# Hybrid block of pooling, convolution and stick-breaking attention with gated merge

A Trainium2 kernel in Tile, and a series of changes to it. Each change is traced through the code, then its result is given.

The kernel normalises 1024 tokens, transposes them into high and low F32R parts `hh` and `hl`, and multiplies these with split weights streamed by `next_w`. Stick-breaking attention runs first, with `logits`, `transposes` and `values` staggered by `LAG` and projection blocks filling the Tensor engine between them. The pooling, convolution and gate projections then use quadrant products with seven multiplications per pair, and branch results pass through DRAM tiles until the merge, the output projection and the post-norm with residual. ScalarE makes the high parts and the sigmoids, while the Vector engine and GpSimd do subtractions and elementwise work. Tile orders reads and writes by their order in the code and hands each tag its slots in order of first write.

## The inputs

The reference program's inputs, by name, type and shape:

~~~text
x: float32 [1, 1024, 1024]
pre_norm_g: float32 [1, 1024]
w_in: float32 [1, 1024, 8192]
pool_w: float32 [1, 4, 128, 128]
pool_scale: float32 [1, 512]
conv_w: float32 [1, 3, 512]
conv_b: float32 [1, 512]
w_branch: float32 [1, 3, 512, 1024]
w_out: float32 [1, 1024, 1024]
post_norm_g: float32 [1, 1024]
~~~

## The kernel

This version passes the check below.

~~~python
from contextlib import ExitStack
import concourse.bass as bass
import concourse.tile as tile
from concourse import mybir
from concourse.masks import make_identity
from concourse._compat import with_exitstack
F32 = mybir.dt.float32
F32R = mybir.dt.float32r
AF = mybir.ActivationFunctionType
ALU = mybir.AluOpType
PSUM = bass.MemoryType.PSUM
P = 128
D = 1024
S = 1024
KB = D // P
HALF = 512
BW = 512
NB = BW // P
EPS = 1e-6
MASKED = -2.0 ** 60
WINDOWS = (2, 4, 8, 16)
PAD = 16
(POOL_V, POOL_G, CONV_X, CONV_GB, CONV_GC, CONV_G, SB_Q, SB_K, SB_V, SB_G, MERGE) = (4 * i for i in range(11))
HALVES = (slice(0, HALF), slice(HALF, S))
TOP, BOT = slice(0, 64), slice(64, P)
def f32(ap):
    return ap.bitcast(F32)
@with_exitstack
def hybrid_block_kernel(ctx, tc, x, g_pre, w_in, pool_w, pool_scale, conv_w, conv_b, w_branch, w_out, g_post, out):
    nc = tc.nc
    op = lambda name, bufs, **kw: ctx.enter_context(tc.tile_pool(name=name, bufs=bufs, **kw))
    const = op("const", 1)
    ps_g = op("ps_g", 3, space=PSUM)
    wraw = op("wraw", 3, side="right")
    wsp = op("wsp", 3)
    bigp = op("big", KB)
    def h_tiles(name):
        return [[bigp.tile([P, 4, HALF], F32R, tag="big", name=f"{name}{kh}_{t}") for t in range(2)] for kh in range(2)]
    hh, hl = h_tiles("hh"), h_tiles("hl")
    def block_halves(blocks):
        return [w_in[b, kh] for b in blocks for kh in range(2)]
    order = []
    for blocks in ([SB_K, SB_V], [SB_V + 1, SB_K + 1, SB_Q + 1], [SB_V + 2, SB_K + 2, SB_Q + 2],
                   [SB_G, SB_V + 3, SB_K + 3, SB_Q + 3], [SB_G + 1, SB_G + 2, SB_G + 3]):
        order += block_halves(blocks)
    ready = []
    def split(raw, hi, lo, eng):
        nc.scalar.copy(hi, raw)
        eng.tensor_tensor(out=lo, in0=raw, in1=f32(hi), op=ALU.subtract)
    def weight(raw, eng):
        hi = wsp.tile([P, HALF], F32R, tag="hi", name="w_hi")
        lo = wsp.tile([P, HALF], F32R, tag="lo", name="w_lo")
        split(raw, hi, lo, eng)
        return hi, lo
    def loaded(src, eng):
        raw = wraw.tile([P, HALF], F32, tag="raw", name="w_raw")
        nc.sync.dma_start(raw, src)
        return weight(raw, eng)
    def stationary():
        for n, src in enumerate(order):
            yield loaded(src, nc.vector if n < 4 else nc.gpsimd)
        first = plan[0][1]
        for kh in range(2):
            yield loaded(w_in[first[0], kh], nc.gpsimd)
        for d in range(KB):
            yield loaded(w_branch[2 * KB + d], nc.vector)
        for what, n in plan:
            if what == "branch":
                yield loaded(w_branch[n], nc.gpsimd)
            else:
                yield from pair_parts(n, n is first)
    source = stationary()
    def next_w(ahead=2):
        while len(ready) < 1 + ahead:
            got = next(source, None)
            if got is None:
                break
            ready.append(got)
        return ready.pop(0)
    plan = [("pair", (POOL_G + g, POOL_V + g)) for g in range(NB)]
    for c in range(NB):
        plan += [("pair", (CONV_X + c, CONV_GC + c)), ("pair", (CONV_GB + c, CONV_G + c))]
    for b in (2, 0, 1):
        for d in range(0, KB, 2):
            plan.append(("pair", (MERGE + b * KB + d, MERGE + b * KB + d + 1)))
            if b == 0 or b == 1 and d < 4:
                plan += [("branch", b * KB + d), ("branch", b * KB + d + 1)]
    plan += [("branch", KB + d) for d in range(4, KB)]
    held = {}
    def pair_parts(pair, first):
        a = {}
        for key, n, kh in (("11", pair[0], 0), ("21", pair[1], 0), ("22", pair[1], 1), ("12", pair[0], 1)):
            a[key] = held["raw"].tile([P, HALF], F32, tag="raw", name="s_raw")
            nc.sync.dma_start(a[key], w_in[n, kh])
        def total(a, b, how):
            o = held["sum"].tile([P, HALF], F32, tag="s", name="s")
            nc.vector.tensor_tensor(out=o, in0=a, in1=b, op=how)
            return o
        if not first:
            yield weight(a["11"], nc.gpsimd)
        s1 = total(a["21"], a["22"], ALU.add)
        s2 = total(s1, a["11"], ALU.subtract)
        yield weight(s2, nc.vector if first else nc.gpsimd)
        if not first:
            yield weight(a["12"], nc.gpsimd)
        yield weight(total(a["11"], a["21"], ALU.subtract), nc.gpsimd)
        yield weight(s1, nc.gpsimd)
        yield weight(a["22"], nc.gpsimd)
        yield weight(total(a["12"], s2, ALU.subtract), nc.gpsimd)
    expo = const.tile([P, 4], F32, name="expo")
    nc.gpsimd.memset(expo, -0.5)
    warm = const.tile([P, 1], F32, name="warm")
    nc.scalar.activation(warm, expo[:, 0:1], AF.Sigmoid)
    ident = const.tile([P, P], F32, name="ident")
    make_identity(nc, ident)
    ones = const.tile([P, 1], F32, name="ones")
    nc.gpsimd.memset(ones, 1.0)
    zeros = const.tile([P, 1], mybir.dt.bfloat16, name="zeros")
    ident_r = const.tile([P, P], F32R, name="ident_r")
    mask_r = const.tile([P, P], F32R, name="mask_r")
    pscale_sb = const.tile([P, NB], F32, name="pscale_sb")
    convw_sb = const.tile([P, NB, 3], F32, name="convw_sb")
    convb_sb = const.tile([P, NB], F32, name="convb_sb")
    rcnt = const.tile([P, 4, PAD], F32, name="rcnt")
    cnt = const.tile([P, PAD], F32, name="cnt")
    def load_small():
        nc.vector.memset(zeros, 0.0)
        nc.scalar.copy(ident_r, ident)
        future = wraw.tile([P, HALF], F32, tag="raw", name="future")[:, 0:P]
        nc.vector.memset(future, 0.0)
        nc.gpsimd.affine_select(out=future, in_=future, pattern=[[-1, P]], compare_op=ALU.is_gt, fill=MASKED, base=0,
                                channel_multiplier=1)
        nc.scalar.copy(mask_r, future)
        nc.sync.dma_start(pscale_sb, pool_scale)
        nc.sync.dma_start(convw_sb, conv_w)
        nc.sync.dma_start(convb_sb, conv_b)
        for t in range(PAD):
            nc.gpsimd.memset(cnt[:, t:t + 1], float(t + 1))
        for gi, w in enumerate(WINDOWS):
            nc.vector.tensor_scalar(out=rcnt[:, gi, :], in0=cnt, scalar1=float(w), scalar2=None, op0=ALU.min)
            nc.vector.reciprocal(out=rcnt[:, gi, :], in_=rcnt[:, gi, :])
    def half_block(ps, ws, t):
        n = 0
        for k in range(KB):
            hi, lo = ws[k // 4]
            a = slice(k % 4 * P, (k % 4 + 1) * P)
            for l, r in ((hi, hh), (hi, hl), (lo, hh)):
                nc.tensor.matmul(ps, l[:, a], r[k // 4][t][:, k % 4, :], start=(n == 0), stop=(n == 3 * KB - 1))
                n += 1
            yield k
    def block(post):
        ws = [next_w(), next_w()]
        for t in range(2):
            ps = ps_g.tile([P, HALF], F32, tag="g", name="g_ps")
            for k in half_block(ps, ws, t):
                if k == KB - 1:
                    post(t, ps)
                yield
    def run(gen):
        for _ in gen:
            pass
    def evict(o, ps, t):
        if t == 0:
            nc.scalar.copy(o, ps)
        else:
            nc.vector.tensor_copy(o, ps)
    def copy_into(o):
        return lambda t, ps: evict(o[:, HALVES[t]], ps, t)
    y_sb = []
    ysb_stack = ExitStack()
    ysb_pool = ysb_stack.enter_context(tc.tile_pool(name="ysb", bufs=4, side="right"))
    qk_stack = ExitStack()
    qkp = qk_stack.enter_context(tc.tile_pool(name="qk", bufs=3))
    def tmp_tile():
        return qkp.tile([P, S], F32, tag="tmp", name="tmp", bufs=2)
    ops = {}
    def part(tag, name, **kw):
        return qkp.tile([P, S], F32R, tag=tag, name=name, **kw)
    def sub(o, a, b):
        nc.vector.tensor_tensor(out=o, in0=a, in1=f32(b), op=ALU.subtract)
    def k_parts(p):
        def post(t, ps):
            ts = HALVES[t]
            if t == 0:
                ops["k", p] = [(part("k", "khi"), part("kl", "klo", bufs=3)) for _ in range(2)]
            for side, other, (hi, lo) in zip((TOP, BOT), (BOT, TOP), ops["k", p]):
                nc.scalar.copy(hi[side, ts], ps[side, :])
                sub(lo[side, ts], ps[side, :], hi[side, ts])
                nc.scalar.copy(hi[other, ts], ps[side, :])
                nc.scalar.copy(lo[other, ts], f32(lo[side, ts]))
        return post
    def q_parts(p):
        def post(t, ps):
            ts = HALVES[t]
            if t == 0:
                ops["q", p] = [part("q", "qa"), part("q", "qb")]
            for side, other, q in zip((TOP, BOT), (BOT, TOP), ops["q", p]):
                nc.scalar.copy(q[side, ts], ps[side, :])
                sub(q[other, ts], ps[side, :], q[side, ts])
        return post
    with tc.tile_pool(name="xp", bufs=1) as xp, tc.tile_pool(name="ps_s", bufs=2, space=PSUM) as ps_s:
        g_bc = xp.tile([P, D], F32, tag="g", name="g_bc")
        nc.scalar.dma_start(g_bc, g_pre.broadcast_to([P, D]))
        xns = []
        def normed(i):
            xt = xp.tile([P, D], F32, tag="xt", name="xt", bufs=8)
            nc.sync.dma_start(xt, x[i * P:(i + 1) * P, :])
            junk = xp.tile([P, D], F32, tag="junk", name="junk")
            ssq = xp.tile([P, 1], F32, tag="ssq", name="ssq", bufs=4)
            nc.scalar.activation(junk, xt, AF.Square, accum_out=ssq)
            var = xp.tile([P, 1], F32, tag="var", name="var", bufs=4)
            nc.vector.tensor_scalar(out=var, in0=ssq, scalar1=1.0 / D, scalar2=EPS, op0=ALU.mult, op1=ALU.add)
            r = xp.tile([P, 1], F32, tag="rstd", name="rstd", bufs=4)
            nc.gpsimd.tensor_tensor(out=r, in0=var, in1=expo[:, 0:1], op=ALU.pow)
            nc.vector.scalar_tensor_tensor(out=xt, in0=xt, scalar=r, in1=g_bc, op0=ALU.mult, op1=ALU.mult)
            xns.append(xt)
        def transposed(i):
            ts = slice(i % 4 * P, (i % 4 + 1) * P)
            for kh in range(2):
                tp = ps_s.tile([P, 4, P], F32, tag="xtp", name="xtp", bufs=4)
                for j in range(4):
                    k = 4 * kh + j
                    nc.tensor.transpose(tp[:, j, :], xns[i][:, k * P:(k + 1) * P], ident)
                hi, lo = hh[kh][i // 4][:, :, ts], hl[kh][i // 4][:, :, ts]
                nc.scalar.copy(hi, tp)
                nc.vector.tensor_tensor(out=lo, in0=tp, in1=f32(hi), op=ALU.subtract)
        for i in range(4):
            normed(i)
        first_w = [next_w(0), next_w(0)]
        for i in range(4):
            transposed(i)
        for i in range(4, 8):
            normed(i)
        q_w = qkp.tile([P, 2, S], F32R, tag="vc", name="q_w", bufs=1)
        second_w = []
        for kh, ks in enumerate(HALVES):
            raw = wraw.tile([P, HALF], F32, tag="raw", name="w_raw")
            nc.sync.dma_start(raw, w_in[SB_Q, kh])
            split(raw, q_w[:, 0, ks], q_w[:, 1, ks], nc.gpsimd)
            second_w.append((q_w[:, 0, ks], q_w[:, 1, ks]))
        blocks = list(zip((first_w, second_w), (k_parts(0), q_parts(0))))
        for t in range(2):
            for ws, post in blocks:
                ps = ps_g.tile([P, HALF], F32, tag="g", name="g_ps")
                run(half_block(ps, ws, t))
                if t == 0 and post is blocks[0][1]:
                    for i in range(4, 8):
                        transposed(i)
                post(t, ps)
    load_small()
    def silu_block(s):
        def post(t, ps):
            nc.scalar.activation(s[:, HALVES[t]], ps, AF.Sigmoid)
            nc.vector.tensor_tensor(out=s[:, HALVES[t]], in0=ps, in1=s[:, HALVES[t]], op=ALU.mult)
        return block(post)
    with tc.tile_pool(name="wt", bufs=3) as wtp, \
            tc.tile_pool(name="au", bufs=3) as au, tc.tile_pool(name="ps_z", bufs=2, space=PSUM) as ps_z, \
            tc.tile_pool(name="ps_w", bufs=2, space=PSUM) as ps_w, \
            tc.tile_pool(name="ps_o", bufs=1, space=PSUM) as ps_o:
        def k_block(p):
            yield from block(k_parts(p))
        def q_block(p):
            yield from block(q_parts(p))
        def v_block(p):
            t = tmp_tile()
            yield from block(copy_into(t))
            ops["vt", p] = t
            if p == 0:
                v_split(0)
        def v_split(p):
            t = ops["vt", p]
            vc = qkp.tile([P, KB, 2, P], F32R, tag="vc", name="vc", bufs=1)
            for b in range(2):
                tp = ps_w.tile([P, 4, 2, 64], F32, tag="tp", name="tp")
                for j in range(4):
                    tok = (4 * b + j) * P
                    nc.tensor.transpose(tp[:, j].rearrange("p a b -> p (a b)"), t[:, tok:tok + P], ident)
                js = slice(4 * b, 4 * b + 4)
                for s in range(2):
                    h_at, l_at = (TOP, BOT) if s == 0 else (BOT, TOP)
                    nc.scalar.copy(vc[:, js, s, h_at], tp[:, :, s, :])
                    sub(vc[:, js, s, l_at], tp[:, :, s, :], vc[:, js, s, h_at])
            ops["v", p] = vc
        def g_block(p):
            s = tmp_tile()
            yield from silu_block(s)
            ops["g", p] = s
            if p < 3:
                nc.gpsimd.tensor_tensor(out=y_sb[p], in0=y_sb[p], in1=s, op=ALU.mult)
        def fillers(p):
            gens = ([v_block(0), v_block(1), k_block(1), q_block(1)], [v_block(2), k_block(2), q_block(2)],
                    [g_block(0), v_block(3), k_block(3), q_block(3)], [g_block(1), g_block(2), g_block(3)])[p]
            for g in gens:
                yield from g
        def logits(p, s, i):
            n = (i + 1) * P
            q = ops["q", p][s]
            k, kl = ops["k", p][s]
            qs = slice(i * P, n)
            sp = au.tile([P, S], F32, tag="sp", name="sp", bufs=4)
            sn = au.tile([P, S], F32, tag="sn", name="sn", bufs=2)
            mid = (i + 1) // 2 * P if n > HALF else 0
            for c0, c1 in ((mid, n), (0, mid)):
                if c0 == c1:
                    continue
                w = c1 - c0
                z = ps_z.tile([P, HALF], F32, tag="z", name="z")
                nc.tensor.matmul(z[:, :w], q[:, qs], k[:, c0:c1], start=True, stop=False)
                if c1 == n:
                    nc.tensor.matmul(z[:, w - P:w], ident_r, mask_r, start=False, stop=False)
                nc.tensor.matmul(z[:, :w], q[:, qs], kl[:, c0:c1], start=False, stop=True)
                nc.scalar.activation(sn[:, c0:c1], z[:, :w], AF.Sigmoid, scale=-0.125)
                nc.scalar.activation(sp[:, c0:c1], z[:, :w], AF.Sigmoid, scale=0.125)
            rev = sn[:, 0:n][:, ::-1]
            nc.vector.tensor_tensor_scan(out=rev, data0=rev, data1=zeros.to_broadcast([P, n]), initial=1.0, op0=ALU.mult,
                                         op1=ALU.max)
            nc.gpsimd.tensor_tensor(out=sp[:, 0:n - 1], in0=sp[:, 0:n - 1], in1=sn[:, 1:n], op=ALU.mult)
            ops["w", p, s, i] = sp
        def transposes(p, s, i):
            sp = ops.pop(("w", p, s, i))
            key = ("wt", p, s, i // 2)
            wh, wl = ops.setdefault(key, ([], []))
            qsub = slice((i % 2) * P, (i % 2) * P + P)
            for c, j0 in enumerate(range(0, i + 1, 4)):
                j1 = min(i + 1, j0 + 4)
                m = j1 - j0
                if c >= len(wh):
                    wh.append(wtp.tile([P, 4, 2 * P], F32R, tag="wh", name="wh"))
                    wl.append(wtp.tile([P, 4, 2 * P], F32R, tag="wl", name="wl"))
                tp = ps_w.tile([P, 4, P], F32, tag="tp", name="tp")
                for j in range(j0, j1):
                    nc.tensor.transpose(tp[:, j - j0, :], sp[:, j * P:(j + 1) * P], ident)
                nc.scalar.copy(wh[c][:, 0:m, qsub], tp[:, 0:m, :])
                sub(wl[c][:, 0:m, qsub], tp[:, 0:m, :], wh[c][:, 0:m, qsub])
        def values(p, s, i):
            wh, wl = ops.pop(("wt", p, s, i // 2))
            vc = ops["v", p]
            rows, other = (BOT, TOP) if s else (TOP, BOT)
            if len(y_sb) <= p:
                y_sb.append(ysb_pool.tile([P, S], F32, tag="ysb", name="ysb"))
            o = ps_o.tile([P, 2 * P], F32, tag="o", name="o")
            for j in range(i + 1):
                cs = slice(0, 2 * P) if j < i else slice(P, 2 * P)
                for wt in (wl, wh):
                    nc.tensor.matmul(o[:, cs], vc[:, j, s, :], wt[j // 4][:, j % 4, cs],
                                     start=(j == 0 and wt is wl), stop=(j == i and wt is wh))
            low = au.tile([P, 2 * P], F32, tag="low", name="low", bufs=2)
            nc.scalar.copy(low[rows, :], o[other, :])
            nc.vector.tensor_tensor(out=y_sb[p][rows, (i - 1) * P:(i + 1) * P], in0=o[rows, :], in1=low[rows, :], op=ALU.add)
        steps = [(p, s, i) for p in range(4) for s in range(2) for i in range(KB)]
        LAG = 3
        AHEAD = 6
        fill = None
        for n in range(len(steps) + LAG + 1):
            if n < len(steps):
                p, s, i = steps[n]
                at = 8 * s + i
                if at == 0:
                    if fill is not None:
                        run(fill)
                    fill = fillers(p)
                    total = (64, 48, 64, 48)[p]
                    used = AHEAD
                    for _ in range(AHEAD):
                        next(fill, None)
                logits(p, s, i)
            else:
                at = 15
            if p == 3:
                done = total * (8 * s + i + 1 + max(0, n - len(steps) + 1)) // (16 + LAG)
            else:
                done = total * (at + 1) // 16
            quota = max(0, done - used)
            used += quota
            for _ in range(quota // 2):
                next(fill, None)
            if 0 <= n - LAG < len(steps):
                transposes(*steps[n - LAG])
            for _ in range(quota - quota // 2):
                next(fill, None)
            m = n - LAG - 1
            if m >= 0 and steps[m][2] % 2 == 1:
                values(*steps[m])
                if steps[m][1:] == (1, KB - 1) and steps[m][0] < 3:
                    v_split(steps[m][0] + 1)
        run(fill)
        for ts in HALVES:
            nc.vector.tensor_tensor(out=y_sb[3][:, ts], in0=y_sb[3][:, ts], in1=ops["g", 3][:, ts], op=ALU.mult)
    qk_stack.close()
    def pool_of(name, bufs, **kw):
        stack = ExitStack()
        return stack.enter_context(tc.tile_pool(name=name, bufs=bufs, reuse_waits="tile", **kw)), stack.close
    dram = op("dram", 1, space=bass.MemoryType.DRAM)
    def kept(name, n):
        return [dram.tile([P, S], F32, tag=f"{name}{i}", name=f"{name}{i}") for i in range(n)]
    proj_d, gp_d, gc_d, yp_d, yc_d = kept("proj", KB), kept("gp", KB), kept("gc", KB), kept("yp", NB), kept("yc", NB)
    def split_y(y, pool):
        hi = pool.tile([P, S], F32R, tag="yhi", name="yhi")
        lo = pool.tile([P, S], F32R, tag="ylo", name="ylo")
        split(y, hi, lo, nc.vector)
        return hi, lo
    def branch_proj(ys, weights, post, banks):
        whi, wlo = weights
        for t in range(2):
            pp = banks.tile([P, HALF], F32, tag="pp", name="pp")
            n = 0
            for k in range(NB):
                a = slice(k * P, (k + 1) * P)
                yh, yl = ys[k]
                for l, r in ((wlo, yh), (whi, yl), (whi, yh)):
                    nc.tensor.matmul(pp, l[:, a], r[:, HALVES[t]], start=(n == 0), stop=(n == 3 * NB - 1))
                    n += 1
            post(HALVES[t], pp)
    ps_p = op("ps_p", 3, space=PSUM)
    tpool = op("quarters", 6, reuse_waits="tile")
    (b11, b12), (b21, b22) = [[(hh[kh][t], hl[kh][t]) for t in range(2)] for kh in range(2)]
    def quarter(name):
        return tuple(tpool.tile([P, 4, HALF], F32R, tag="t", name=f"{name}{x}") for x in "hl")
    t1, t2, t3 = quarter("t1"), quarter("t2"), quarter("t3")
    t4 = b12
    ysp, close_ysp = pool_of("ysp", 4)
    stp, close_stp = pool_of("stp", 2)
    def build_quarters(j):
        def temp():
            return stp.tile([P, HALF], F32, tag="q", name="q", bufs=6)
        def whole(b):
            o = temp()
            nc.vector.tensor_tensor(out=o, in0=f32(b[0][:, j, :]), in1=f32(b[1][:, j, :]), op=ALU.add)
            return o
        def minus(a, b, q):
            o = temp()
            nc.vector.tensor_tensor(out=o, in0=a, in1=b, op=ALU.subtract)
            split(o, q[0][:, j, :], q[1][:, j, :], nc.vector)
            return o
        f12, f22 = whole(b12), whole(b22)
        d1 = minus(f12, whole(b11), t1)
        d2 = minus(f22, d1, t2)
        minus(f22, f12, t3)
        minus(whole(b21), d2, t4)
    def product(b):
        hi, lo = next_w()
        at_g = turn[0] % 5 < 3
        bank = ps_g.tile([P, HALF], F32, tag="g", name="g_ps") if at_g else held["q"].tile([P, HALF], F32, tag="q", name="q_ps")
        turn[0] += 1
        n = 0
        for j in range(4):
            a = slice(j * P, (j + 1) * P)
            for l, r in ((hi, b[0]), (hi, b[1]), (lo, b[0])):
                nc.tensor.matmul(bank, l[:, a], r[:, j, :], start=(n == 0), stop=(n == 11))
                n += 1
        return bank
    turn = [0]
    early = []
    early += [product(b11), product(b21)]
    y_parts = [split_y(y, ysp) for y in y_sb]
    ysb_stack.close()
    held["raw"] = op("sraw", 5, side="right", reuse_waits="tile")
    held["sum"] = op("ssum", 3, side="right", reuse_waits="tile")
    for d in range(KB):
        o = stp.tile([P, S], F32, tag="o", name="proj")
        branch_proj(y_parts, next_w(), lambda ts, pp: nc.scalar.copy(o[:, ts], pp), ps_p)
        nc.sync.dma_start(proj_d[d], o)
        if d % 2 == 0:
            build_quarters(d // 2)
    close_stp()
    close_ysp()
    gpool = op("gates", 4, side="right", reuse_waits="tile")
    tmps = op("tmps", 1, side="right", reuse_waits="tile")
    held["q"] = op("ps_q", 2, space=PSUM, reuse_waits="tile")
    def run_pair(fin0, fin1, mid=None):
        m1, u2, u3 = [tmps.tile([P, HALF], F32, tag=t, name=t) for t in ("m1", "u2", "u3")]
        p1, p2 = early or (product(b11), None)
        nc.scalar.copy(m1, p1)
        if p2 is not None:
            fin0(0, p2, m1)
            early.clear()
        added(u2, product(t2), m1)
        if p2 is None:
            fin0(0, product(b21), m1)
        added(u3, product(t3), u2)
        m5 = product(t1)
        added(u2, m5, u2)
        fin1(1, m5, u3)
        fin1(0, product(t4), u3)
        if mid is not None:
            mid()
        fin0(1, product(b22), u2)
    def added(o, ps, add):
        nc.vector.tensor_tensor(out=o, in0=ps, in1=add, op=ALU.add)
    def copy_fin(o):
        return lambda t, ps, add: added(o[:, HALVES[t]], ps, add)
    def gate_fin(g):
        def fin(t, ps, add):
            o = g[:, HALVES[t]]
            added(o, ps, add)
            nc.scalar.activation(o, o, AF.Sigmoid)
        return fin
    def summed(ps, add):
        u = gpool.tile([P, HALF], F32, tag="pr", name="u", bufs=2)
        added(u, ps, add)
        return u
    def silu_fin(s):
        def fin(t, ps, add):
            u = summed(ps, add)
            nc.scalar.activation(s[:, HALVES[t]], u, AF.Sigmoid)
            nc.vector.tensor_tensor(out=s[:, HALVES[t]], in0=u, in1=s[:, HALVES[t]], op=ALU.mult)
        return fin
    def times_fin(o):
        def fin(t, ps, add):
            u = summed(ps, add)
            nc.vector.tensor_tensor(out=o[:, HALVES[t]], in0=u, in1=o[:, HALVES[t]], op=ALU.mult)
        return fin
    def padded(pool, tag, bufs=1):
        return pool.tile([P, PAD + S], F32, tag=tag, name=tag, bufs=bufs)
    def conv_branch(pool, mid):
        for c in range(NB):
            xc = padded(pool, "pb2")[:, PAD:]
            z = padded(pool, "pb0")
            nc.vector.memset(z[:, 0:PAD], 0.0)
            run_pair(copy_fin(xc), copy_fin(z[:, PAD:]), mid if c == 0 else None)
            nc.vector.tensor_tensor(out=z[:, PAD:], in0=z[:, PAD:], in1=xc, op=ALU.mult)
            acc = padded(pool, "pb1")[:, PAD:]
            nc.vector.tensor_scalar(out=acc, in0=z[:, PAD - 2:PAD - 2 + S], scalar1=convw_sb[:, c, 0:1],
                                    scalar2=convb_sb[:, c:c + 1], op0=ALU.mult, op1=ALU.add)
            for j in (1, 2):
                nc.vector.scalar_tensor_tensor(out=acc, in0=z[:, PAD - 2 + j:PAD - 2 + j + S], scalar=convw_sb[:, c, j:j + 1],
                                               in1=acc, op0=ALU.mult, op1=ALU.add)
            s = gpool.tile([P, S], F32, tag="g", name="sig")
            run_pair(times_fin(acc), silu_fin(s))
            nc.vector.tensor_tensor(out=s, in0=acc, in1=s, op=ALU.mult)
            nc.sync.dma_start(yc_d[c], s)
    def pool_branch(pool):
        raw = wraw.tile([P, HALF], F32, tag="raw", name="pw")
        pw_hi = pool.tile([P, HALF], F32R, tag="pwh", name="pwh", bufs=1)
        pw_lo = pool.tile([P, HALF], F32R, tag="pwl", name="pwl", bufs=1)
        nc.sync.dma_start(raw, pool_w)
        split(raw, pw_hi, pw_lo, nc.vector)
        def mix(gi, s, ph, pl):
            a = slice(gi * P, (gi + 1) * P)
            for t in range(2):
                mx = ps_p.tile([P, HALF], F32, tag="pp", name="mx")
                for n, (l, r) in enumerate(((pw_lo, ph), (pw_hi, pl), (pw_hi, ph))):
                    nc.tensor.matmul(mx, l[:, a], r[:, HALVES[t]], start=(n == 0), stop=(n == 2))
                nc.vector.scalar_tensor_tensor(out=s[:, HALVES[t]], in0=mx, scalar=pscale_sb[:, gi:gi + 1],
                                               in1=s[:, HALVES[t]], op0=ALU.mult, op1=ALU.mult)
            nc.sync.dma_start(yp_d[gi], s)
        last = None
        for gi, w in enumerate(WINDOWS):
            v, nxt, spare = padded(pool, "v", 2), padded(pool, "pb1"), padded(pool, "pb2")
            cur = v
            for b_ in (v, nxt, spare):
                nc.vector.memset(b_[:, 0:PAD], 0.0)
            s = gpool.tile([P, S], F32, tag="g", name="sig")
            run_pair(silu_fin(s), copy_fin(v[:, PAD:]), last)
            sh = 1
            while sh < w:
                nc.vector.tensor_tensor(out=nxt[:, PAD:], in0=cur[:, PAD:], in1=cur[:, PAD - sh:PAD + S - sh], op=ALU.add)
                cur, nxt, spare = nxt, spare, nxt
                sh *= 2
            hd = pool.tile([P, PAD], F32, tag="phd", name="phd", bufs=1)
            nc.vector.tensor_tensor(out=hd, in0=cur[:, PAD:2 * PAD], in1=rcnt[:, gi, :], op=ALU.mult)
            nc.vector.scalar_tensor_tensor(out=nxt[:, PAD:], in0=cur[:, PAD:], scalar=1.0 / w, in1=v[:, PAD:],
                                           op0=ALU.mult, op1=ALU.subtract)
            nc.vector.tensor_tensor(out=nxt[:, PAD:2 * PAD], in0=hd, in1=v[:, PAD:2 * PAD], op=ALU.subtract)
            ph = gpool.tile([P, S], F32R, tag="g", name="ph")
            pl = gpool.tile([P, S], F32R, tag="g", name="pl")
            split(nxt[:, PAD:], ph, pl, nc.vector)
            last = lambda gi=gi, s=s, ph=ph, pl=pl: mix(gi, s, ph, pl)
        return last
    def gate_pair():
        gs = [gpool.tile([P, S], F32, tag="g", name="g") for _ in range(2)]
        run_pair(gate_fin(gs[0]), gate_fin(gs[1]))
        return gs
    def part_of(src, ts):
        o = gpool.tile([P, HALF], F32, tag="pr", name="pr", bufs=2)
        nc.sync.dma_start(o, src[:, ts])
        return o
    def parts_in_dram(d):
        return [part_of(proj_d[d], ts) for ts in HALVES]
    work, close_work = pool_of("work", 2)
    conv_branch(work, pool_branch(work))
    close_work()
    for d in range(0, KB, 2):
        prs = parts_in_dram(d)
        for i, g in enumerate(gate_pair()):
            for ts, pr in zip(HALVES, prs if i == 0 else parts_in_dram(d + 1)):
                nc.vector.tensor_tensor(out=g[:, ts], in0=g[:, ts], in1=pr, op=ALU.mult)
            nc.sync.dma_start(proj_d[d + i], g)
    ypp, close_ypp = pool_of("ypp", 4)
    def y_parts_of(srcs):
        parts = []
        for src in srcs:
            hi = ypp.tile([P, S], F32R, tag="yhi", name="yhi")
            lo = ypp.tile([P, S], F32R, tag="ylo", name="ylo")
            for ts in HALVES:
                split(part_of(src, ts), hi[:, ts], lo[:, ts], nc.vector)
            parts.append((hi, lo))
        return parts
    def merged(ys, d, g, prs, take):
        def post(ts, pp):
            nc.vector.tensor_tensor(out=g[:, ts], in0=pp, in1=g[:, ts], op=ALU.mult)
            nc.gpsimd.tensor_tensor(out=g[:, ts], in0=prs[0 if ts is HALVES[0] else 1], in1=g[:, ts], op=ALU.add)
            if take is not None:
                take(d, ts, g[:, ts])
        branch_proj(ys, next_w(), post, ps_p)
        if take is None:
            nc.sync.dma_start(proj_d[d], g)
    def gated(ys, pairs=KB // 2):
        for d in range(0, 2 * pairs, 2):
            prs = parts_in_dram(d)
            for i, g in enumerate(gate_pair()):
                merged(ys, d + i, g, prs if i == 0 else parts_in_dram(d + 1), None)
    m_parts = {}
    def take_merged(d, ts, m):
        if d not in m_parts:
            o = tpool.tile([P, 2, S], F32R, tag="t", name="m") if d < 4 else bigp.tile([P, 2, S], F32R, tag="big", name="m")
            m_parts[d] = (o[:, 0, :], o[:, 1, :])
        split(m, m_parts[d][0][:, ts], m_parts[d][1][:, ts], nc.vector)
    def out_weight(o, d, es):
        raw = wraw.tile([P, HALF], F32, tag="raw", name="wo_raw")
        nc.sync.dma_start(raw, w_out[d, :, es])
        split(raw, o[:, 0, :], o[:, 1, :], nc.gpsimd)
        return o[:, 0, :], o[:, 1, :]
    wo = ([], [])
    def taken_back():
        back = tpool.tile([P, 2, S], F32, tag="t", name="back")
        for d in range(KB):
            if d < 4:
                m = back[:, d % 2, :]
                nc.sync.dma_start(m, proj_d[d])
                take_merged(d, slice(0, S), m)
            if d % 2 == 0:
                o = bigp.tile([P, 4, HALF], F32R, tag="big", name="oh")
            wo[0].append(out_weight(o[:, d % 2 * 2:d % 2 * 2 + 2, :], d, HALVES[0]))
            yield d
    coming_back = taken_back()
    waiting = []
    def take(*merged_half):
        waiting.append(merged_half)
        if len(waiting) > 1:
            take_merged(*waiting.pop(0))
        next(coming_back, None)
    gated(y_parts_of(yp_d))
    y_conv = y_parts_of(yc_d)
    gated(y_conv, 2)
    gs = gate_pair() + gate_pair()
    next(coming_back)
    for d in range(4, KB):
        merged(y_conv, d, gs[d - 4], parts_in_dram(d), take)
    take_merged(*waiting.pop(0))
    for _ in coming_back:
        pass
    close_ypp()
    wo1p = op("wo1", KB, reuse_waits="tile")
    fin = op("fin", 1, reuse_waits="tile")
    late = tpool.tile([P, 2, S], F32, tag="t", name="late")
    gpost_sb, junk = late[:, 0, :], late[:, 1, 0:HALF]
    nc.sync.dma_start(gpost_sb, g_post.broadcast_to([P, D]))
    for d in range(KB):
        wo[1].append(out_weight(wo1p.tile([P, 2, HALF], F32R, tag="wo", name="wo"), d, HALVES[1]))
    def out_products(i, ps, ds, h, es):
        a = slice(i * P, (i + 1) * P)
        for d in ds:
            (mh, ml), (oh, ol) = m_parts[d], wo[h][d]
            for n, (l, r) in enumerate(((ml, oh), (mh, ol), (mh, oh))):
                nc.tensor.matmul(ps, l[:, a], r[:, es], start=(d == 0 and n == 0), stop=(d == KB - 1 and n == 2))
    turn = [0]
    def out_bank():
        turn[0] += 1
        return (ps_g.tile([P, HALF], F32, tag="g", name="o_ps") if turn[0] % 2
                else ps_p.tile([P, HALF], F32, tag="pp", name="o_ps"))
    def square(ps, var):
        ssq = fin.tile([P, 1], F32, tag="ssq", name="ssq", bufs=4)
        nc.scalar.activation(junk[:, 0:ps.shape[-1]], ps, AF.Square, accum_out=ssq)
        o = fin.tile([P, 1], F32, tag="var", name="var", bufs=S // P + 4)
        if var is None:
            nc.vector.tensor_scalar(out=o, in0=ssq, scalar1=1.0 / D, scalar2=EPS, op0=ALU.mult, op1=ALU.add)
        else:
            nc.vector.scalar_tensor_tensor(out=o, in0=ssq, scalar=1.0 / D, in1=var, op0=ALU.mult, op1=ALU.add)
        return o
    def scaled(ps, o, es):
        nc.vector.tensor_tensor(out=o, in0=ps, in1=gpost_sb[:, es], op=ALU.mult)
    kept_o, kept_var = [], []
    def first_half(i, ps):
        kept_var.append(square(ps, None))
        o = (held["raw"].tile([P, HALF], F32, tag="raw", name="o0") if i < 5
             else held["sum"].tile([P, HALF], F32, tag="s", name="o0"))
        scaled(ps, o, HALVES[0])
        kept_o.append(o)
    n_tok = S // P
    ahead = [ps_g.tile([P, HALF], F32, tag="g", name="o_ps") for _ in range(3)]
    for ds in (range(KB - 1), range(KB - 1, KB)):
        for i in range(3):
            out_products(i, ahead[i], ds, 0, slice(0, HALF))
    for i in range(n_tok):
        if i < 3:
            ps = ahead[i]
        else:
            ps = out_bank()
            out_products(i, ps, range(KB), 0, slice(0, HALF))
        first_half(i, ps)
    for i in range(n_tok):
        a = slice(i * P, (i + 1) * P)
        xr = gpool.tile([P, D], F32, tag="g", name="xr")
        nc.sync.dma_start(xr, x[a, :])
        o1 = gpool.tile([P, HALF], F32, tag="pr", name="o1", bufs=2)
        var = kept_var[i]
        pieces = (slice(0, HALF),) if i < n_tok - 1 else (slice(0, 256), slice(256, HALF))
        for es in pieces:
            ps = out_bank()[:, 0:es.stop - es.start]
            out_products(i, ps, range(KB), 1, es)
            var = square(ps, var)
            scaled(ps, o1[:, es], slice(HALF + es.start, HALF + es.stop))
        r = fin.tile([P, 1], F32, tag="rstd", name="rstd", bufs=2)
        nc.gpsimd.tensor_tensor(out=r, in0=var, in1=expo[:, 0:1], op=ALU.pow)
        for o, es in [(kept_o[i], HALVES[0])] + [(o1[:, es], slice(HALF + es.start, HALF + es.stop)) for es in pieces]:
            nc.vector.scalar_tensor_tensor(out=o, in0=o, scalar=r, in1=xr[:, es], op0=ALU.mult, op1=ALU.add)
            nc.sync.dma_start(out[a, es], o)
_INS = ["x", "pre_norm_g", "w_in", "pool_w", "pool_scale", "conv_w", "conv_b", "w_branch", "w_out", "post_norm_g"]
_OUTS = [((S, D), "float32")]
def kernel(**inputs):
    import numpy as _np
    import concourse.bacc as _bacc
    import concourse.tile as _tile
    from concourse import mybir as _mybir
    from concourse.bass_utils import run_bass_kernel_spmd as _run
    x = _np.asarray(inputs["x"]).reshape(S, D)
    v = {"x": x}
    v.update((name, _np.asarray(inputs[name])) for name in _INS[1:])
    rows = lambda a, n: a.reshape(n, P).T
    v["pre_norm_g"] = v["pre_norm_g"].reshape(1, D)
    nb = v["w_in"].shape[-1] // P
    v["w_in"] = v["w_in"].reshape(2, 4, P, nb, P).transpose(3, 0, 2, 1, 4).reshape(nb, 2, P, HALF)
    v["pool_w"] = v["pool_w"].reshape(NB, P, P).transpose(1, 0, 2).reshape(P, HALF)
    v["pool_scale"] = rows(v["pool_scale"], NB)
    v["conv_w"] = v["conv_w"].reshape(3, NB, P).transpose(2, 1, 0)
    v["conv_b"] = rows(v["conv_b"], NB)
    v["w_branch"] = v["w_branch"].reshape(3, NB, P, KB, P).transpose(0, 3, 2, 1, 4).reshape(3 * KB, P, HALF)
    v["w_out"] = v["w_out"].reshape(KB, P, D)
    v["post_norm_g"] = v["post_norm_g"].reshape(1, D)
    nc = _bacc.Bacc("TRN2", target_bir_lowering=False, num_devices=1)
    arrays, args = {}, []
    for name in v:
        a = _np.ascontiguousarray(v[name])
        arrays[f"in_{name}_dram"] = a
        args.append(nc.dram_tensor(f"in_{name}_dram", a.shape, _mybir.dt.from_np(a.dtype), kind="ExternalInput").ap())
    for i, (shape, dtype) in enumerate(_OUTS):
        dt = _mybir.dt.from_np(_np.dtype(dtype))
        args.append(nc.dram_tensor(f"out_{i}_dram", shape, dt, kind="ExternalOutput").ap())
    with _tile.TileContext(nc) as tc:
        hybrid_block_kernel(tc, *args)
    r = _run(nc, [arrays], core_ids=[0])
    return _np.asarray(r.results[0]["out_0_dram"]).reshape(1, S, D)
~~~

## The check

Each version is built for the chip and then run in the instruction-level simulator with its race detector on. The run must end, and the outputs must be finite and agree with the reference within bounds. A version can fail by a data race (a PSUM bank conflict among them), a semaphore race, a deadlock, NaN or inf, wrong values, a read of memory that it has not written, or a refusal by the build. The simulator fills memory that was never written with NaN and refuses most reads of bytes that still belong to an earlier tile. Tile gives a tile its slot at its first write; tiles of one tag take their slots in the order in which the code first writes them, while other ready work may be reordered; a deadlock over slots is found when the kernel is built.

## Change 1, to the kernel above

~~~diff
--- before.py
+++ after.py
@@ -58,7 +58,7 @@
         return weight(raw, eng)
     def stationary():
         for n, src in enumerate(order):
-            yield loaded(src, nc.vector if n < 4 else nc.gpsimd)
+            yield loaded(src, nc.vector if 2 <= n < 4 else nc.gpsimd)
         first = plan[0][1]
         for kh in range(2):
             yield loaded(w_in[first[0], kh], nc.gpsimd)
@@ -139,13 +139,13 @@
         for gi, w in enumerate(WINDOWS):
             nc.vector.tensor_scalar(out=rcnt[:, gi, :], in0=cnt, scalar1=float(w), scalar2=None, op0=ALU.min)
             nc.vector.reciprocal(out=rcnt[:, gi, :], in_=rcnt[:, gi, :])
-    def half_block(ps, ws, t):
+    def half_block(ps, ws, t, cols=slice(0, HALF)):
         n = 0
         for k in range(KB):
             hi, lo = ws[k // 4]
             a = slice(k % 4 * P, (k % 4 + 1) * P)
             for l, r in ((hi, hh), (hi, hl), (lo, hh)):
-                nc.tensor.matmul(ps, l[:, a], r[k // 4][t][:, k % 4, :], start=(n == 0), stop=(n == 3 * KB - 1))
+                nc.tensor.matmul(ps[:, cols], l[:, a], r[k // 4][t][:, k % 4, cols], start=(n == 0), stop=(n == 3 * KB - 1))
                 n += 1
             yield k
     def block(post):
@@ -200,11 +200,12 @@
         return post
     with tc.tile_pool(name="xp", bufs=1) as xp, tc.tile_pool(name="ps_s", bufs=2, space=PSUM) as ps_s:
         g_bc = xp.tile([P, D], F32, tag="g", name="g_bc")
-        nc.scalar.dma_start(g_bc, g_pre.broadcast_to([P, D]))
         xns = []
         def normed(i):
             xt = xp.tile([P, D], F32, tag="xt", name="xt", bufs=8)
             nc.sync.dma_start(xt, x[i * P:(i + 1) * P, :])
+            if i == 1:
+                nc.sync.dma_start(g_bc, g_pre.broadcast_to([P, D]))
             junk = xp.tile([P, D], F32, tag="junk", name="junk")
             ssq = xp.tile([P, 1], F32, tag="ssq", name="ssq", bufs=4)
             nc.scalar.activation(junk, xt, AF.Square, accum_out=ssq)
@@ -224,29 +225,38 @@
                 hi, lo = hh[kh][i // 4][:, :, ts], hl[kh][i // 4][:, :, ts]
                 nc.scalar.copy(hi, tp)
                 nc.vector.tensor_tensor(out=lo, in0=tp, in1=f32(hi), op=ALU.subtract)
-        for i in range(4):
-            normed(i)
+        def q_weights():
+            for kh, ks in enumerate(HALVES):
+                raw = wraw.tile([P, HALF], F32, tag="raw", name="w_raw")
+                nc.sync.dma_start(raw, w_in[SB_Q, kh])
+                split(raw, q_w[:, 0, ks], q_w[:, 1, ks], nc.gpsimd)
+                yield q_w[:, 0, ks], q_w[:, 1, ks]
+        normed(0)
+        normed(1)
         first_w = [next_w(0), next_w(0)]
-        for i in range(4):
-            transposed(i)
+        transposed(0)
+        normed(2)
+        q_w = qkp.tile([P, 2, S], F32R, tag="vc", name="q_w", bufs=1)
+        second_w = list(q_weights())
+        transposed(1)
+        normed(3)
+        k_post, q_post = k_parts(0), q_parts(0)
+        k_ps, q_ps = [ps_g.tile([P, HALF], F32, tag="g", name="g_ps") for _ in range(2)]
+        run(half_block(k_ps, first_w, 0, slice(0, 256)))
+        transposed(2)
+        run(half_block(q_ps, second_w, 0, slice(0, 256)))
+        transposed(3)
         for i in range(4, 8):
             normed(i)
-        q_w = qkp.tile([P, 2, S], F32R, tag="vc", name="q_w", bufs=1)
-        second_w = []
-        for kh, ks in enumerate(HALVES):
-            raw = wraw.tile([P, HALF], F32, tag="raw", name="w_raw")
-            nc.sync.dma_start(raw, w_in[SB_Q, kh])
-            split(raw, q_w[:, 0, ks], q_w[:, 1, ks], nc.gpsimd)
-            second_w.append((q_w[:, 0, ks], q_w[:, 1, ks]))
-        blocks = list(zip((first_w, second_w), (k_parts(0), q_parts(0))))
-        for t in range(2):
-            for ws, post in blocks:
-                ps = ps_g.tile([P, HALF], F32, tag="g", name="g_ps")
-                run(half_block(ps, ws, t))
-                if t == 0 and post is blocks[0][1]:
-                    for i in range(4, 8):
-                        transposed(i)
-                post(t, ps)
+        for i, (ps, ws, post) in enumerate(((k_ps, first_w, k_post), (q_ps, second_w, q_post))):
+            for n in half_block(ps, ws, 0, slice(256, HALF)):
+                if i == 1 and n % 2 == 1:
+                    transposed(4 + n // 2)
+            post(0, ps)
+        for ws, post in ((first_w, k_post), (second_w, q_post)):
+            ps = ps_g.tile([P, HALF], F32, tag="g", name="g_ps")
+            run(half_block(ps, ws, 1))
+            post(1, ps)
     load_small()
     def silu_block(s):
         def post(t, ps):
@@ -592,14 +602,16 @@
         for src in srcs:
             hi = ypp.tile([P, S], F32R, tag="yhi", name="yhi")
             lo = ypp.tile([P, S], F32R, tag="ylo", name="ylo")
-            for ts in HALVES:
-                split(part_of(src, ts), hi[:, ts], lo[:, ts], nc.vector)
+            y = gpool.tile([P, S], F32, tag="g", name="y")
+            nc.sync.dma_start(y, src)
+            split(y, hi, lo, nc.vector)
             parts.append((hi, lo))
         return parts
     def merged(ys, d, g, prs, take):
         def post(ts, pp):
             nc.vector.tensor_tensor(out=g[:, ts], in0=pp, in1=g[:, ts], op=ALU.mult)
-            nc.gpsimd.tensor_tensor(out=g[:, ts], in0=prs[0 if ts is HALVES[0] else 1], in1=g[:, ts], op=ALU.add)
+            adder = nc.gpsimd if take is None else nc.vector
+            adder.tensor_tensor(out=g[:, ts], in0=prs[0 if ts is HALVES[0] else 1], in1=g[:, ts], op=ALU.add)
             if take is not None:
                 take(d, ts, g[:, ts])
         branch_proj(ys, next_w(), post, ps_p)
@@ -656,8 +668,6 @@
     late = tpool.tile([P, 2, S], F32, tag="t", name="late")
     gpost_sb, junk = late[:, 0, :], late[:, 1, 0:HALF]
     nc.sync.dma_start(gpost_sb, g_post.broadcast_to([P, D]))
-    for d in range(KB):
-        wo[1].append(out_weight(wo1p.tile([P, 2, HALF], F32R, tag="wo", name="wo"), d, HALVES[1]))
     def out_products(i, ps, ds, h, es):
         a = slice(i * P, (i + 1) * P)
         for d in ds:
@@ -667,7 +677,7 @@
     turn = [0]
     def out_bank():
         turn[0] += 1
-        return (ps_g.tile([P, HALF], F32, tag="g", name="o_ps") if turn[0] % 2
+        return (ps_g.tile([P, HALF], F32, tag="g", name="o_ps") if turn[0] > 3 and turn[0] % 2 == 0
                 else ps_p.tile([P, HALF], F32, tag="pp", name="o_ps"))
     def square(ps, var):
         ssq = fin.tile([P, 1], F32, tag="ssq", name="ssq", bufs=4)
@@ -699,6 +709,7 @@
             ps = out_bank()
             out_products(i, ps, range(KB), 0, slice(0, HALF))
         first_half(i, ps)
+        wo[1].append(out_weight(wo1p.tile([P, 2, HALF], F32R, tag="wo", name="wo"), i, HALVES[1]))
     for i in range(n_tok):
         a = slice(i * P, (i + 1) * P)
         xr = gpool.tile([P, D], F32, tag="g", name="xr")
~~~

The change interleaves the opening loads, norms, transposes and column-halved K and Q products, moves the `g_bc` load into `normed`, loads `y_parts_of` sources whole, moves some work between engines, and reorders output weights and banks. Two things are to be checked: whether the second column group in `k_ps` and `q_ps` leaves columns 0–255 intact, and whether `g_bc` is written before every `normed` call that reads it.

`k_ps` and `q_ps` are `[P, HALF]` F32 tiles, 2 KiB per partition, so each fills one bank. Columns 0–255 receive 24 matmuls, opened by `start=True`; columns 256–511 receive 24 more later, opened the same way. The Trainium skill's page "PSUM — Partial Sum Buffer" states that such an opening clears written bits over the whole bank but keeps the data it does not write. No matmul adds to columns 0–255 afterwards, and `post(0, ps)` only reads. The first column group survives.

`g_bc` has one writer, the DMA under `if i == 1:`, which the code issues inside `normed(1)`. The call `normed(0)` comes first. There the condition is false, and `nc.vector.scalar_tensor_tensor(out=xt, in0=xt, scalar=r, in1=g_bc, op0=ALU.mult, op1=ALU.mult)` reads all 1024 columns of `g_bc`. Dependencies follow the order of the code, so this read has no earlier write to wait for; the DMA has to wait for the read instead. Calls from `normed(1)` on do follow the DMA, but `normed(0)` takes bytes of `g_bc` that nothing has filled.

Verdict: it reads memory that it has not written, or goes out of bounds.

Result: the version read memory that it had not written, or went out of bounds.

~~~text
RuntimeError: Attempt to read data for sbuf tensor g_bc_109 (id: 26) accessed memory that's uninitialized
~~~

## Change 2, to the kernel above

~~~diff
--- before.py
+++ after.py
@@ -592,14 +592,16 @@
         for src in srcs:
             hi = ypp.tile([P, S], F32R, tag="yhi", name="yhi")
             lo = ypp.tile([P, S], F32R, tag="ylo", name="ylo")
-            for ts in HALVES:
-                split(part_of(src, ts), hi[:, ts], lo[:, ts], nc.vector)
+            y = gpool.tile([P, S], F32, tag="g", name="y")
+            nc.sync.dma_start(y, src)
+            split(y, hi, lo, nc.vector)
             parts.append((hi, lo))
         return parts
     def merged(ys, d, g, prs, take):
         def post(ts, pp):
             nc.vector.tensor_tensor(out=g[:, ts], in0=pp, in1=g[:, ts], op=ALU.mult)
-            nc.gpsimd.tensor_tensor(out=g[:, ts], in0=prs[0 if ts is HALVES[0] else 1], in1=g[:, ts], op=ALU.add)
+            adder = nc.gpsimd if take is None else nc.vector
+            adder.tensor_tensor(out=g[:, ts], in0=prs[0 if ts is HALVES[0] else 1], in1=g[:, ts], op=ALU.add)
             if take is not None:
                 take(d, ts, g[:, ts])
         branch_proj(ys, next_w(), post, ps_p)
~~~

The change makes `y_parts_of` load each source as one full-width tile of tag `"g"` in `gpool` instead of two `"pr"` halves, and runs the addition in `merged` on the Vector engine when `take` is given. Two things are to be checked: whether the four `"g"` slots always come free for `y` and the gate tiles, and whether `take_merged` reads each half of `g` after its addition.

`gpool` has four `"g"` slots. Each `y` is filled by one DMA and read only by the two instructions of `split(y, hi, lo, nc.vector)`. That `split` also needs `yhi` and `ylo` slots; for `y_conv` they are freed by the matmuls of `gated(y_parts_of(yp_d))`, which need no later `"g"` tile. A gate pair takes two slots and returns them after `nc.sync.dma_start(proj_d[d], g)`. `gs = gate_pair() + gate_pair()` takes all four, and the code asks `gpool` for no other `"g"` tile before `xr`, by which time `take_merged` has read all four. Every wait for a slot ends.

In `post` the Vector engine multiplies into `g[:, ts]`, `adder` adds into the same bytes, and only then does `take` queue the half. Four values of `d` give eight halves: `take` pops seven, and `take_merged(*waiting.pop(0))` after the loop pops the eighth. Each `split` in `take_merged` stands behind its addition in the code and reads the bytes it wrote, so Tile makes both the copy and the subtraction wait for it.

Verdict: it passes the check.

Result: the version passed the check.

## Change 3, on top of change 2

~~~diff
--- before.py
+++ after.py
@@ -58,7 +58,7 @@
         return weight(raw, eng)
     def stationary():
         for n, src in enumerate(order):
-            yield loaded(src, nc.vector if n < 4 else nc.gpsimd)
+            yield loaded(src, nc.vector if 2 <= n < 4 else nc.gpsimd)
         first = plan[0][1]
         for kh in range(2):
             yield loaded(w_in[first[0], kh], nc.gpsimd)
@@ -139,13 +139,13 @@
         for gi, w in enumerate(WINDOWS):
             nc.vector.tensor_scalar(out=rcnt[:, gi, :], in0=cnt, scalar1=float(w), scalar2=None, op0=ALU.min)
             nc.vector.reciprocal(out=rcnt[:, gi, :], in_=rcnt[:, gi, :])
-    def half_block(ps, ws, t):
+    def half_block(ps, ws, t, cols=slice(0, HALF)):
         n = 0
         for k in range(KB):
             hi, lo = ws[k // 4]
             a = slice(k % 4 * P, (k % 4 + 1) * P)
             for l, r in ((hi, hh), (hi, hl), (lo, hh)):
-                nc.tensor.matmul(ps, l[:, a], r[k // 4][t][:, k % 4, :], start=(n == 0), stop=(n == 3 * KB - 1))
+                nc.tensor.matmul(ps[:, cols], l[:, a], r[k // 4][t][:, k % 4, cols], start=(n == 0), stop=(n == 3 * KB - 1))
                 n += 1
             yield k
     def block(post):
@@ -200,11 +200,13 @@
         return post
     with tc.tile_pool(name="xp", bufs=1) as xp, tc.tile_pool(name="ps_s", bufs=2, space=PSUM) as ps_s:
         g_bc = xp.tile([P, D], F32, tag="g", name="g_bc")
-        nc.scalar.dma_start(g_bc, g_pre.broadcast_to([P, D]))
         xns = []
-        def normed(i):
+        def load(i):
             xt = xp.tile([P, D], F32, tag="xt", name="xt", bufs=8)
             nc.sync.dma_start(xt, x[i * P:(i + 1) * P, :])
+            xns.append(xt)
+        def normed(i):
+            xt = xns[i]
             junk = xp.tile([P, D], F32, tag="junk", name="junk")
             ssq = xp.tile([P, 1], F32, tag="ssq", name="ssq", bufs=4)
             nc.scalar.activation(junk, xt, AF.Square, accum_out=ssq)
@@ -213,7 +215,6 @@
             r = xp.tile([P, 1], F32, tag="rstd", name="rstd", bufs=4)
             nc.gpsimd.tensor_tensor(out=r, in0=var, in1=expo[:, 0:1], op=ALU.pow)
             nc.vector.scalar_tensor_tensor(out=xt, in0=xt, scalar=r, in1=g_bc, op0=ALU.mult, op1=ALU.mult)
-            xns.append(xt)
         def transposed(i):
             ts = slice(i % 4 * P, (i % 4 + 1) * P)
             for kh in range(2):
@@ -224,29 +225,44 @@
                 hi, lo = hh[kh][i // 4][:, :, ts], hl[kh][i // 4][:, :, ts]
                 nc.scalar.copy(hi, tp)
                 nc.vector.tensor_tensor(out=lo, in0=tp, in1=f32(hi), op=ALU.subtract)
-        for i in range(4):
+        def q_weights():
+            for kh, ks in enumerate(HALVES):
+                raw = wraw.tile([P, HALF], F32, tag="raw", name="w_raw")
+                nc.sync.dma_start(raw, w_in[SB_Q, kh])
+                split(raw, q_w[:, 0, ks], q_w[:, 1, ks], nc.gpsimd)
+                yield q_w[:, 0, ks], q_w[:, 1, ks]
+        load(0)
+        load(1)
+        nc.sync.dma_start(g_bc, g_pre.broadcast_to([P, D]))
+        normed(0)
+        normed(1)
+        first_w = [next_w(0), next_w(0)]
+        load(2)
+        load(3)
+        transposed(0)
+        normed(2)
+        q_w = qkp.tile([P, 2, S], F32R, tag="vc", name="q_w", bufs=1)
+        second_w = list(q_weights())
+        transposed(1)
+        normed(3)
+        k_post, q_post = k_parts(0), q_parts(0)
+        k_ps, q_ps = [ps_g.tile([P, HALF], F32, tag="g", name="g_ps") for _ in range(2)]
+        run(half_block(k_ps, first_w, 0, slice(0, 256)))
+        transposed(2)
+        run(half_block(q_ps, second_w, 0, slice(0, 256)))
+        transposed(3)
+        for i in range(4, 8):
+            load(i)
             normed(i)
-        first_w = [next_w(0), next_w(0)]
-        for i in range(4):
-            transposed(i)
-        for i in range(4, 8):
-            normed(i)
-        q_w = qkp.tile([P, 2, S], F32R, tag="vc", name="q_w", bufs=1)
-        second_w = []
-        for kh, ks in enumerate(HALVES):
-            raw = wraw.tile([P, HALF], F32, tag="raw", name="w_raw")
-            nc.sync.dma_start(raw, w_in[SB_Q, kh])
-            split(raw, q_w[:, 0, ks], q_w[:, 1, ks], nc.gpsimd)
-            second_w.append((q_w[:, 0, ks], q_w[:, 1, ks]))
-        blocks = list(zip((first_w, second_w), (k_parts(0), q_parts(0))))
-        for t in range(2):
-            for ws, post in blocks:
-                ps = ps_g.tile([P, HALF], F32, tag="g", name="g_ps")
-                run(half_block(ps, ws, t))
-                if t == 0 and post is blocks[0][1]:
-                    for i in range(4, 8):
-                        transposed(i)
-                post(t, ps)
+        for i, (ps, ws, post) in enumerate(((k_ps, first_w, k_post), (q_ps, second_w, q_post))):
+            for n in half_block(ps, ws, 0, slice(256, HALF)):
+                if i == 1 and n % 2 == 1:
+                    transposed(4 + n // 2)
+            post(0, ps)
+        for ws, post in ((first_w, k_post), (second_w, q_post)):
+            ps = ps_g.tile([P, HALF], F32, tag="g", name="g_ps")
+            run(half_block(ps, ws, 1))
+            post(1, ps)
     load_small()
     def silu_block(s):
         def post(t, ps):
@@ -658,8 +674,6 @@
     late = tpool.tile([P, 2, S], F32, tag="t", name="late")
     gpost_sb, junk = late[:, 0, :], late[:, 1, 0:HALF]
     nc.sync.dma_start(gpost_sb, g_post.broadcast_to([P, D]))
-    for d in range(KB):
-        wo[1].append(out_weight(wo1p.tile([P, 2, HALF], F32R, tag="wo", name="wo"), d, HALVES[1]))
     def out_products(i, ps, ds, h, es):
         a = slice(i * P, (i + 1) * P)
         for d in ds:
@@ -669,7 +683,7 @@
     turn = [0]
     def out_bank():
         turn[0] += 1
-        return (ps_g.tile([P, HALF], F32, tag="g", name="o_ps") if turn[0] % 2
+        return (ps_g.tile([P, HALF], F32, tag="g", name="o_ps") if turn[0] > 3 and turn[0] % 2 == 0
                 else ps_p.tile([P, HALF], F32, tag="pp", name="o_ps"))
     def square(ps, var):
         ssq = fin.tile([P, 1], F32, tag="ssq", name="ssq", bufs=4)
@@ -701,6 +715,7 @@
             ps = out_bank()
             out_products(i, ps, range(KB), 0, slice(0, HALF))
         first_half(i, ps)
+        wo[1].append(out_weight(wo1p.tile([P, 2, HALF], F32R, tag="wo", name="wo"), i, HALVES[1]))
     for i in range(n_tok):
         a = slice(i * P, (i + 1) * P)
         xr = gpool.tile([P, D], F32, tag="g", name="xr")
~~~

The change separates `load` from `normed`, interleaves the opening transposes with column-halved K and Q products, moves the first weights' subtraction to GpSimd, and spreads the second-half output weights over the first output loop with a new bank order. Two things are to be checked: whether `xns[i]` and `g_bc` are written before `normed(i)` reads them, and whether the second column group in `k_ps` and `q_ps` preserves the first.

`load` alone appends to `xns`, and its calls run 0, 1, 2, 3 and then 4 to 7, so `xns[i]` is token block `i`. The tag `"xt"` has eight slots for these eight tiles. Each `normed(i)` stands after `load(i)`, and the `g_bc` DMA stands before `normed(0)`. Every read in `normed` therefore has its write ahead of it.

`k_ps` and `q_ps` fill one 2 KiB bank each. Columns 0–255 need blocks 0 and 1, transposed before the first group; columns 256–511 need blocks 2 and 3, transposed before the second. By the Trainium skill's page "PSUM — Partial Sum Buffer", the second `start=True` clears bits, not data, and no matmul returns to columns 0–255. `post` reads both groups whole. Blocks 4 to 7 are transposed at `n` = 1, 3, 5, 7, before the products with `t` 1.

`wo[1]` gains its eight entries in eight slots before the second output loop. `out_bank` stays on `ps_p` for turns 1 to 3; turn 4 comes at `i` 6, after `first_half` has read the three `ahead` banks.

Verdict: it passes the check.

Result: the version passed the check.

## Change 4, on top of change 3

~~~diff
--- before.py
+++ after.py
@@ -58,7 +58,7 @@
         return weight(raw, eng)
     def stationary():
         for n, src in enumerate(order):
-            yield loaded(src, nc.vector if 2 <= n < 4 else nc.gpsimd)
+            yield loaded(src, nc.vector if n < 4 else nc.gpsimd)
         first = plan[0][1]
         for kh in range(2):
             yield loaded(w_in[first[0], kh], nc.gpsimd)
@@ -123,14 +123,14 @@
     convb_sb = const.tile([P, NB], F32, name="convb_sb")
     rcnt = const.tile([P, 4, PAD], F32, name="rcnt")
     cnt = const.tile([P, PAD], F32, name="cnt")
-    def load_small():
+    def masks(future):
         nc.vector.memset(zeros, 0.0)
         nc.scalar.copy(ident_r, ident)
-        future = wraw.tile([P, HALF], F32, tag="raw", name="future")[:, 0:P]
         nc.vector.memset(future, 0.0)
         nc.gpsimd.affine_select(out=future, in_=future, pattern=[[-1, P]], compare_op=ALU.is_gt, fill=MASKED, base=0,
                                 channel_multiplier=1)
         nc.scalar.copy(mask_r, future)
+    def load_small():
         nc.sync.dma_start(pscale_sb, pool_scale)
         nc.sync.dma_start(convw_sb, conv_w)
         nc.sync.dma_start(convb_sb, conv_b)
@@ -234,11 +234,14 @@
         load(0)
         load(1)
         nc.sync.dma_start(g_bc, g_pre.broadcast_to([P, D]))
+        load(2)
+        masks(xp.tile([P, P], F32, tag="future", name="future"))
         normed(0)
         normed(1)
         first_w = [next_w(0), next_w(0)]
-        load(2)
         load(3)
+        load(4)
+        load(5)
         transposed(0)
         normed(2)
         q_w = qkp.tile([P, 2, S], F32R, tag="vc", name="q_w", bufs=1)
@@ -252,7 +255,8 @@
         run(half_block(q_ps, second_w, 0, slice(0, 256)))
         transposed(3)
         for i in range(4, 8):
-            load(i)
+            if i > 5:
+                load(i)
             normed(i)
         for i, (ps, ws, post) in enumerate(((k_ps, first_w, k_post), (q_ps, second_w, q_post))):
             for n in half_block(ps, ws, 0, slice(256, HALF)):
~~~

The change moves the mask constants out of `load_small` into `masks`, called early with a `future` tile from `xp`, issues loads 2, 4 and 5 sooner, and returns the first weights' subtraction to the Vector engine. Two things are to be checked: whether `zeros`, `ident_r` and `mask_r` are complete before `logits` reads them, and whether each `xns[i]` is loaded once, in index order, before `normed(i)`.

`zeros`, `ident_r` and `mask_r` belong to `const`, which stays open through the kernel, and `masks` writes each once, ahead of `normed(0)`. `make_identity(nc, ident)` stands earlier still. `future` passes from a Vector memset to GpSimd `affine_select` to the ScalarE copy into `mask_r`; each step reads what the one before wrote, so Tile orders them across engines. Every `logits` call comes later in the code, and its mask matmul and its scan wait for these writes. `future` has its own tag in `xp` and no reader after that copy, so closing `xp` removes nothing still needed.

`load` alone appends to `xns`. Its calls are 0, 1 and 2 before `masks`, then 3, 4 and 5 after `first_w`, then 6 and 7 under `if i > 5:`. That is eight appends in index order, into eight `"xt"` slots. `normed(2)` and `normed(3)` follow their loads, `normed(4)` and `normed(5)` find theirs issued earlier, and 6 and 7 load in their own iteration. Each `normed(i)` scales its own block once.

Verdict: it passes the check.

Result: the version passed the check.

## Change 5, on top of change 3

~~~diff
--- before.py
+++ after.py
@@ -215,6 +215,7 @@
             r = xp.tile([P, 1], F32, tag="rstd", name="rstd", bufs=4)
             nc.gpsimd.tensor_tensor(out=r, in0=var, in1=expo[:, 0:1], op=ALU.pow)
             nc.vector.scalar_tensor_tensor(out=xt, in0=xt, scalar=r, in1=g_bc, op0=ALU.mult, op1=ALU.mult)
+            xns.append(xt)
         def transposed(i):
             ts = slice(i % 4 * P, (i % 4 + 1) * P)
             for kh in range(2):
~~~

The change adds `xns.append(xt)` at the end of `normed`, while `load` keeps its own append of the same tile. Two things are to be checked: whether `xns[i]` is the tile of token block `i` at every call of `normed(i)` and `transposed(i)`, and whether each `xt` tile is scaled by its `rstd` and `g_bc` exactly once before its transposes fill `hh` and `hl`.

`load(0)` and `load(1)` make `xns` the tiles of blocks 0 and 1. `normed(0)` and `normed(1)` then append the same two again, so indices 2 and 3 also name blocks 0 and 1. `load(2)` and `load(3)` land at indices 4 and 5. `normed(2)` takes `xns[2]`, block 0, and appends it at index 6; `normed(3)` takes block 1 and appends it at index 7. In the loop, `load(4)` lands at index 8, while `normed(4)` to `normed(7)` take `xns[4]` to `xns[7]`: blocks 2, 3, 0 and 1. Only indices 0 and 1 match their token blocks.

Block 0 is normalised by `normed(0)`, `normed(2)` and `normed(6)`, block 1 likewise three times, and blocks 4 to 7 never. `transposed(2)` fills the columns of block 2 in `hh` and `hl` with block 0 scaled by `g_bc` twice, and `transposed(6)` fills those of block 6 with block 0 scaled three times. Every byte read has been written, so the values stay finite, but output rows from 256 on are computed from the wrong tokens.

Verdict: it gives wrong values.

Result: the version gave wrong values.

~~~text
output 0 (1, 1024, 1024): relative error 8.674e-01 (under 2e-2 is asked for); farthest at (0, 792, 693): -5.485118865966797 for 1.4625226259231567
~~~

## Change 6, on top of change 3

~~~diff
--- before.py
+++ after.py
@@ -123,14 +123,14 @@
     convb_sb = const.tile([P, NB], F32, name="convb_sb")
     rcnt = const.tile([P, 4, PAD], F32, name="rcnt")
     cnt = const.tile([P, PAD], F32, name="cnt")
-    def load_small():
+    def masks(future):
         nc.vector.memset(zeros, 0.0)
         nc.scalar.copy(ident_r, ident)
-        future = wraw.tile([P, HALF], F32, tag="raw", name="future")[:, 0:P]
         nc.vector.memset(future, 0.0)
         nc.gpsimd.affine_select(out=future, in_=future, pattern=[[-1, P]], compare_op=ALU.is_gt, fill=MASKED, base=0,
                                 channel_multiplier=1)
         nc.scalar.copy(mask_r, future)
+    def load_small():
         nc.sync.dma_start(pscale_sb, pool_scale)
         nc.sync.dma_start(convw_sb, conv_w)
         nc.sync.dma_start(convb_sb, conv_b)
@@ -234,11 +234,14 @@
         load(0)
         load(1)
         nc.sync.dma_start(g_bc, g_pre.broadcast_to([P, D]))
+        load(2)
+        masks(xp.tile([P, P], F32, tag="future", name="future"))
         normed(0)
         normed(1)
         first_w = [next_w(0), next_w(0)]
-        load(2)
         load(3)
+        load(4)
+        load(5)
         transposed(0)
         normed(2)
         q_w = qkp.tile([P, 2, S], F32R, tag="vc", name="q_w", bufs=1)
@@ -252,7 +255,8 @@
         run(half_block(q_ps, second_w, 0, slice(0, 256)))
         transposed(3)
         for i in range(4, 8):
-            load(i)
+            if i > 5:
+                load(i)
             normed(i)
         for i, (ps, ws, post) in enumerate(((k_ps, first_w, k_post), (q_ps, second_w, q_post))):
             for n in half_block(ps, ws, 0, slice(256, HALF)):
@@ -608,16 +612,14 @@
         for src in srcs:
             hi = ypp.tile([P, S], F32R, tag="yhi", name="yhi")
             lo = ypp.tile([P, S], F32R, tag="ylo", name="ylo")
-            y = gpool.tile([P, S], F32, tag="g", name="y")
-            nc.sync.dma_start(y, src)
-            split(y, hi, lo, nc.vector)
+            for ts in HALVES:
+                split(part_of(src, ts), hi[:, ts], lo[:, ts], nc.vector)
             parts.append((hi, lo))
         return parts
     def merged(ys, d, g, prs, take):
         def post(ts, pp):
             nc.vector.tensor_tensor(out=g[:, ts], in0=pp, in1=g[:, ts], op=ALU.mult)
-            adder = nc.gpsimd if take is None else nc.vector
-            adder.tensor_tensor(out=g[:, ts], in0=prs[0 if ts is HALVES[0] else 1], in1=g[:, ts], op=ALU.add)
+            nc.gpsimd.tensor_tensor(out=g[:, ts], in0=prs[0 if ts is HALVES[0] else 1], in1=g[:, ts], op=ALU.add)
             if take is not None:
                 take(d, ts, g[:, ts])
         branch_proj(ys, next_w(), post, ps_p)
~~~

The change builds the mask constants early in `masks` with a `future` tile from `xp`, issues loads 2, 4 and 5 sooner, and restores half-width `part_of` loads in `y_parts_of` and the GpSimd addition in `merged`. Two things are to be checked: whether the two `"pr"` slots of `gpool` suffice for every `part_of` and `summed` tile, and whether `mask_r`, `ident_r` and `zeros` are complete before `logits`.

Tag `"pr"` has two slots. In `y_parts_of` each `part_of` tile is read by one `split` and then free; the `yhi` and `ylo` slots that this `split` needs are fresh for `yp_d` and, for `yc_d`, released by earlier matmuls, which use no `"pr"` tile. In `gated`, `parts_in_dram(d)` takes both slots, and `gate_pair` runs `gate_fin`, which adds straight into `g` and never calls `summed`. The two GpSimd additions of the first `merged` then read the pair, and only afterwards does the code ask for `parts_in_dram(d + 1)`. In the pooling and convolution branches each `summed` tile is consumed inside the `fin` call that made it. The loop that multiplies gates by `proj_d` parts and the last `merged` loop likewise read one pair before they ask for the next. Two slots suffice.

`zeros`, `ident_r` and `mask_r` lie in `const` and are written in `masks`, before `normed(0)`. `future` goes from Vector memset to GpSimd `affine_select` to the ScalarE copy, ordered through its bytes. All `logits` calls stand later and wait for these writes.

The `load` calls run 0, 1, 2, then 3, 4, 5, then 6 and 7 under `if i > 5:`, so `xns[i]` is block `i` and precedes `normed(i)`.

Verdict: it passes the check.

Result: the version passed the check.
